# A change to a kernel

A Trainium2 kernel in raw Bass. Each change is traced through the code before it is run; then its result is given, and at the end why.

## The inputs

From the reference program:

~~~python
D_MODEL = 1024
BATCH = 1
SEQ = 256
DEPTH = 2
GRID_W = 64
CTX_LEN = 256
HEAD_DIM = 64
NA_HEADS = 8
NA_WIN_H = 8
NA_WIN_W = 16
GQA_Q_HEADS = 8
GQA_KV_HEADS = 2
GQA_REP = GQA_Q_HEADS // GQA_KV_HEADS
NA_WIDTH = NA_HEADS * HEAD_DIM
GQA_Q_WIDTH = GQA_Q_HEADS * HEAD_DIM
GQA_KV_WIDTH = GQA_KV_HEADS * HEAD_DIM
IN_SIZES = (NA_WIDTH, NA_WIDTH, NA_WIDTH, GQA_Q_WIDTH, GQA_KV_WIDTH, GQA_KV_WIDTH, D_MODEL, D_MODEL)
IN_COLS = sum(IN_SIZES)
IN_SPLITS = tuple(int(v) for v in np.cumsum(IN_SIZES)[:-1])
D_FF = -(-(8 * D_MODEL) // (3 * 256)) * 256
Q_BLOCK = 128
ROPE_THETA = 10000.0
EPS = 1e-6
SCALE = HEAD_DIM ** -0.5
CHUNK = 64
N_HEADS_FOX = 6
N_HEADS_SB = 5
N_HEADS_DSA = 5
W_FOX = N_HEADS_FOX * HEAD_DIM
W_SB = N_HEADS_SB * HEAD_DIM
W_DSA = N_HEADS_DSA * HEAD_DIM
KV_LATENT = 128
N_IDX_HEADS = 4
IDX_DIM = 64
TOPK_MAX = 256
ROPE_THETA_2 = 500000.0
ROPE_DIM = HEAD_DIM // 4
D_FF_2 = 2816
N_BRANCH = 3
_drawn_inputs = setup_inputs
def setup_inputs(seed=0):
    out = dict(first_inputs(seed))
    for name, value in second_inputs(seed + 1).items():
        if name != "x":
            out[name + "_2"] = value
    return out
def setup_inputs(seed=0):
    import zlib
    import numpy as np
    out = dict(_drawn_inputs(seed))
    spreads = {}
    factors = {'norm1': 4.241,
     'na_rpb': 4.119,
     'q_gain': 8.0,
     'k_gain': 7.967,
     'g_ffn1_2': 3.015,
     'g_kv_latent_2': 7.344,
     'g_idx_k_2': 4.015,
     'g_ffn2_2': 4.574,
     'g_final_2': 2.772}
    for name, (base, spread) in spreads.items():
        noise = np.random.default_rng([zlib.crc32(name.encode()), seed]).standard_normal(out[name].shape)
        drawn = base * np.exp(spread * noise) if base else spread * noise
        out[name] = __import__('jax').numpy.asarray(drawn.astype(out[name].dtype))
    for name, factor in factors.items():
        out[name] = (out[name] * factor).astype(out[name].dtype)
    return out
~~~

## The kernel

This version passes the check below. Parts that the changes do not touch are left out, as marked.

~~~python
import itertools
from contextlib import ExitStack
import concourse.bass as bass
import numpy as np
from concourse import mybir
F32 = mybir.dt.float32
F32R = mybir.dt.float32r
ALU = mybir.AluOpType
ACT = mybir.ActivationFunctionType
AX_X = mybir.AxisListType.X
P = 128
S = 256
D = 1024
KC = D // P
DH = 64
DEPTH = 2
GRID_W = 64
WIN_W = 16
# ... lines 19 to 27 left out
RING = 4
# ... lines 29 to 32 left out
T_BANKS = (5, 6)
V_BANK = 7
MOD_BANK, TURN_BANK = 3, 4
QI, KI, CKV = 16, 14, 15
QX, KX = 8, 11
# ... lines 38 to 44 left out
NVEC = _at
CON = {}
# ... lines 47 to 54 stand in the diff
        CON[_name] = (_block, _at, _n)
        _at += _n
    _end[_block] = _at
NCON, NTAB = _end[0], _end[2]
def constants():
    con = [np.zeros((P, n), np.float32) for n in (NCON, NTAB, NTAB)]
    def put(name, a):
        block, o, n = CON[name]
        con[block][:, o:o + n] = np.asarray(a, np.float32).reshape(P, n)
# ... lines 64 to 67 left out
    put("sum_heads", m[None] == 2 * i[None] + p[:, None] // DH)
    i, m = np.divmod(np.arange(2 * 32), 32)
    put("sum_kv", np.where(i[None] == 0, 0.5 * (m[None] < 2), m[None] == p[:, None] // DH))
# ... lines 71 to 97 stand in the diff
    k = t[None, None, :]
    start = np.clip(q % GRID_W - WIN_W // 2, 0, GRID_W - WIN_W)
    inside = (k % GRID_W >= start) & (k % GRID_W < start + WIN_W)
    put("na_mask", np.where(inside, 0.0, NEG))
# ... lines 102 to 110 left out
        self.bank, self.room, self.full, self.taken = bank, room, full, taken
# ... lines 112 to 115 left out
        self.slot, self.landed = n % RING, 0
# ... lines 117 to 120 left out
class Plan:
    def __init__(self):
# ... lines 123 to 128 stand in the diff
    def fill(self, bank, takers=1):
        f = Fill(bank, self.taken[bank], self.full[bank] + 1, self.taken[bank] + takers)
        self.full[bank], self.taken[bank] = f.full, f.taken
        return f
    def unread(self, bank, *n):
        return dict(bank=bank, room=self.taken[bank], n=n)
    def linear(self):
        self.lin += 1
        if (self.lin - 1) % LIN == self.held:
            self.lin += 1
        return self.fill((self.lin - 1) % LIN)
    def piece(self, src, length, split=True):
        p = Piece(len(self.pieces), len(self.splits) if split else None, src, length)
        self.in_slot[p.slot] += 16 * len(p.srcs)
        p.landed = self.in_slot[p.slot]
# ... lines 144 to 147 left out
    def count(self, name, n=1):
        self.counts[name] = self.counts.get(name, 0) + n
        return self.counts[name]
# ... lines 151 to 160 left out
def hybrid_kernel(nc, xt, vec_d, con_d, tables_d, rpb, w, out):
    with ExitStack() as ctx:
        def sb(name, n, kind=F32):
            return ctx.enter_context(nc.sbuf_tensor(name, [P, n], kind))
        def over(name, n, at, kind=F32R):
            return nc.alloc_sbuf_tensor_at(name, [P, n], kind, offset=at)
        def sem(name):
            return ctx.enter_context(nc.semaphore(name))
# ... lines 169 to 179 left out
        arena = sb("arena", 13824)
# ... lines 181 to 191 left out
        kvup = sb("kvup", 192)
# ... lines 193 to 195 left out
        ps = [ctx.enter_context(nc.psum_tensor(f"ps{i}", [P, 512], F32)) for i in range(8)]
# ... lines 197 to 211 left out
        hroot, turned_by = y1[:, 4 * SQ:5 * SQ], y1[:, 5 * SQ:6 * SQ]
        feat2, kc2 = arena[:, 0:4608], arena[:, 4864:5120]
# ... lines 214 to 216 left out
        hroot2, turned_by2, relu_t = arena[:, 12428:12684], arena[:, 12684:13196], arena[:, 13196:13708]
# ... lines 218 to 248 left out
        def at_T(a, c, T, o=0, n=None):
# ... lines 250 to 252 left out
        def v(name, at=0, n=1):
            return vec[:, VEC[name] + at:VEC[name] + at + n]
        def cn(name, a=0, b=None):
            block, o, n = CON[name]
            return (tables if block else con)[:, o + a:o + (n if b is None else b)]
        ident = cn("ident")
        s_tables, s_vec, s_con, s_x, s_rpb, s_kvup, s_out = (sem(n) for n in (
            "tables_landed", "vec_landed", "con_landed", "x_landed", "rpb_landed", "kvup_landed", "out_stored"))
        landed = [sem(f"slot{i}_landed") for i in range(RING)]
        mod_landed, mod_used = [sem(f"mod_piece{i}_landed") for i in range(2)], sem("mod_piece_used")
        first_landed, s_spread = [sem(f"first_mod{i}_landed") for i in range(8)], sem("spread_landed")
        summed_sel_ready, first_added, first_lo_in = sem("summed_sel_ready"), sem("first_squares_added"), sem("first_rows_in")
        mod_acc, mod_sums = sem("mod_products_added"), sem("mod_rows_summed")
        psum_full = [sem(f"psum{i}_full") for i in range(8)]
# ... lines 267 to 272 stand in the diff
        silu_done, hid_hi_ready, hid_ready = sem("silu_done"), sem("hidden_hi_ready"), sem("hidden_ready")
        two_in, two_out, gains_ready = sem("two_norms_in"), sem("two_norms_out"), sem("gains_ready")
        hsquares, hrecips, rope_ready = sem("hsquares"), sem("hrecips"), sem("rope_ready")
        na_bias_ready, sel_ready, key_twice = sem("na_bias_ready"), sem("selection_ready"), sem("index_key_twice")
        keys_swapped, odd_lo_ready = sem("keys_swapped"), sem("odd_h_lo_ready")
        exp_r, recip_r, probs_r = sem("exp_ready"), sem("recip_ready"), sem("probs_ready")
        f_x, f_ln, f_ls = sem("forget_logits"), sem("forget_ln"), sem("log_sigmoid_ready")
        relu_r, relu_used = sem("relu_ready"), sem("relu_used")
        z_abs, z_exp, z_ln, z_sp, z_a = (sem(n) for n in (
            "sb_abs_ready", "sb_exp_ready", "sb_ln_ready", "sb_softplus_ready", "sb_a_ready"))
        sig_r, mg_part, mg_full, mg_hi_ready, mg_ready = (sem(n) for n in (
            "sigmoid_ready", "merged_part", "merged_full", "merged_hi_ready", "merged_ready"))
        y_hi_ready, y_ready, pad_ready = sem("y_hi_ready"), sem("y_ready"), sem("pad_ready")
        out_ready = sem("out_ready")
        dve_chain, act_chain = sem("dve_chain"), sem("act_chain")
        plan = Plan()
        add, fill, linear, piece, count = plan.add, plan.fill, plan.linear, plan.piece, plan.count
# ... lines 290 to 308 left out
        def mod_rows(l, units):
            to_sum, to_turn, summed_by = [], [], {}
            def behind():
                for total in to_sum:
                    add("mod_sum", **total)
                turns = [add("mod_turn", l=l, j=t["j"], of=t["f"], f=fill(TURN_BANK)) for t in to_turn]
# ... lines 315 to 333 left out
        def mod_loads(l, js, bufs, after=None, src=mod_src):
# ... lines 335 to 348 left out
        def sums(T, two=False):
            direct = dict(alone=turns_of[0] % 2, sq=plan.counts["squares"]) if last_alone[0] else {}
            return dict(T=T, two=two, added=plan.counts["sq_added"], f=fill(V_BANK), n=count("norm"), **direct)
        def spread(T, two=False):
            return dict(f2=fill(T_BANKS[0]), g=fill(T_BANKS[1]) if two else None)
        def half_norm(l, which, s, stride=SQ):
# ... lines 355 to 370 left out
        def by_stream(tiles, terms, g, src, l, which, among, x_left=KC + 2):
# ... lines 372 to 403 left out
        def full_norm(T, l, which, ahead=False):
# ... lines 405 to 417 left out
        def prep(c, T, kind, g=None, s=None):
# ... lines 419 to 429 left out
        def feat(name, src, chunks, T, length=SLOT, fresh=None, norm=None, l=0):
# ... lines 431 to 445 left out
        def tok(name, src, n, length, cols, T, dst, scaled=False, n_out=None):
            ps_ = [piece(src[k], length) for k in range(n)]
            fs = [linear() if n == 1 else fill(3 + t) for t in range(T // P)]
            feats[name, 0] = fs[-1]
            add("tok", pieces=ps_, cols=cols, T=T, dst=dst, fs=fs, scaled=scaled, n=n_out or cols)
        def gate_up(src, i, T, fresh=None, norm=None, scaled=False, wide=False):
# ... lines 452 to 462 left out
        def resid(srcs, tiles, T, how, parts, g=None, nxt=None):
            pieces, tiles = [piece(s, n) for s, n in srcs], [(c, linear()) for c in tiles]
# ... lines 465 to 484 left out
        def att(g, n=1, inside=False):
            for _ in range(n):
# ... lines 487 to 499 left out
                if 3 <= i < len(steps) + 3 and steps[i - 3]["t"] == 1:
                    p = steps[i - 3]["p"]
                    p["V"] = fill(V_BANK)
                    if p["done"]:
                        g["split"].append((p, p["done"]))
                if 2 <= i < len(steps) + 2:
                    steps[i - 2]["T"] = [fill(T_BANKS[h]) for h in range(steps[i - 2]["p"]["heads"])]
                if i < len(steps) + 3:
# ... lines 508 to 516 stand in the diff
                        n=count("hnorm"), sq=[count("hsquares") for _ in chunks])
        def head_squares(hn, *which):
            for i in which:
                add("head_squares", hn=hn, i=i)
        def head_sums(hn):
            hn["f"] = fill(T_BANKS[0])
            add("head_sums", hn=hn)
        def head_spread(hn, *which):
            hn["spread"].update((i, fill(T_BANKS[i % 2])) for i in which)
            add("head_spread", hn=hn, which=which)
        def first_tiles(f):
# ... lines 528 to 535 left out
            turned = [fill(V_BANK) for _ in range(2)]
# ... lines 537 to 584 left out
        def first_block(l):
# ... lines 586 to 588 left out
            if l == 0:
                turned, first = first_tiles(f)
# ... lines 591 to 595 left out
            k = feat("gk", f[6].rearrange("p (k n) -> p k n", k=KC)[:, :, DH:DH + P], [0], SQ, length=KC * P, fresh=fresh if last else None)
            nq = [feat("naq", f[i], [2 * i, 2 * i + 1], T) for i in range(2)] if last else []
            nk = [feat("nak", f[2 + i], [2 * i, 2 * i + 1], SQ) for i in range(2)]
# ... lines 599 to 604 stand in the diff
                            y=y1[:, i * 512 + q0:i * 512 + q0 + S], causal=False, after=(feats["nav", 0],), na=8 * (l + 1),
                            bias=(lambda h, t: (2 * i + h) * 512 + t * S) if k0 == 0 else None, wide=True, done=ready(i, q0))
# ... lines 607 to 631 left out
            if l == 0:
# ... lines 633 to 658 left out
                def two_steps(last=True):
# ... lines 660 to 664 left out
                    inside = g["last"]
# ... lines 666 to 676 left out
                two_steps()
                head_sums(hn)
# ... lines 679 to 690 stand in the diff
                g2 = attention([gq_pair(i, 0, 0, SQ) for i in range(4)] + [gq_pair(i, S, S, S) for i in range(4)])
                g["steps"] += g2["steps"]
# ... lines 693 to 703 stand in the diff
                    two_steps()
                turn(unit)
                two_steps(last=False)
                plan.items[-1]["keep"] = 1
            else:
# ... lines 709 to 723 left out
                head_squares(hn, 4)
                run_all(nk[0])
# ... lines 726 to 746 stand in the diff
                for c in range(16):
                    next(gates)
                    if c % 2 == 0:
                        plan.items[-1]["keep"] = 1
# ... lines 751 to 824 left out
        def second_block(l):
# ... lines 826 to 831 left out
            def chunks(i, **kw):
                pair, src = ([(CKV, KX), (QI, QI + 1), (12, 13), (6, 7), (QX, 9), (0, 1), (2, 3), (4, 5)][i],
                             [[(0, P, cols(7, P, P)), (P, DH, cols(5, P, DH)), (P + DH, DH, key_i[:, :, 0:DH])], f[8], f[6], f[3],
                              [(0, DH, cols(4, 0, DH)), (DH, DH, cols(7, 0, DH)), (P, P, cols(4, P, P))], f[0], f[1], f[2]][i])
                return feat(f"2f{l}", src, list(pair), S, **kw)
            def fc(c):
                return feats[f"2f{l}", c]
# ... lines 839 to 846 stand in the diff
                next(tile)
                opened["p"] = plan.items[-1]["p"]
                plan.items[-1]["mids"] = {at: [(it["kind"], it) for it in its] for at, its in groups.items()}
# ... lines 850 to 855 left out
            def stick_z(*hs):
                items = []
                for h in hs:
                    zs.append(fill(S_BANKS[h % 2]))
                    items.append(add("stick_z", h=h, f=zs[-1], n=5 * l + h, after=fc(10), inside=True))
                return items
            accs = []
            def stick_acc(*hs):
# ... lines 864 to 871 stand in the diff
            head_squares(hn, 0, 1)
# ... lines 873 to 895 stand in the diff
            forget = dict(l=l, after=feats[f"vb{l}", 0], n=count("fox_ls"))
            add("fox_x", **forget)
            among(t, lambda: {12: stick_z(0, 1)})
# ... lines 899 to 978 left out
        items, splits = plan.items, plan.splits
        block = ctx.enter_context(nc.Block())
        @block.sync
        def _(sp):
            sp.dma_start(vec[:, :], vec_d).then_inc(s_vec, 16)
            for s in range(2):
                sp.dma_start(X[:, s * KC * S:(s + 1) * KC * S].rearrange("p (c t) -> p c t", c=KC), xt[s]).then_inc(s_x, 16)
            sp.dma_start(con[:, 0:CON["spread"][1]], con_d[:, 0:CON["spread"][1]]).then_inc(s_con, 16)
            def first_mod(half):
                for i in range(4):
# ... lines 989 to 994 stand in the diff
                    first_mod(1)
                    sp.dma_start(con[:, CON["spread"][1]:], con_d[:, CON["spread"][1]:]).then_inc(s_spread, 16)
                if p.n >= RING:
                    sp.wait_ge(piece_begun, p.n - RING + 2)
                for a, n, src in p.srcs:
                    dst = ring[p.slot][:, 0:p.length]
                    if len(src.shape) == 3:
# ... lines 1002 to 1007 stand in the diff
                    .then_inc(s_out, 16)
            sp.wait_ge(s_out, 64)
        @block.tensor
        def _(pe):
# ... lines 1012 to 1016 left out
            def between(st, i):
                if "unread" in st:
                    u = st["unread"]
                    if i == 0:
                        pe.wait_ge(psum_taken[u["bank"]], u["room"])
                    unread(u["n"][i], u["bank"])
            def room(f):
                if f.room:
                    pe.wait_ge(psum_taken[f.bank], f.room)
            def taken(*fs):
                for f in fs:
                    pe.wait_ge(psum_taken[f.bank], f.taken)
# ... lines 1029 to 1032 left out
            def product(fs, n, groups, fresh=None, need=None, at_col=0, mids={}, more=False, hold=False, odd=None):
# ... lines 1034 to 1036 left out
                first, at_mm = left[0], 0
                for p, terms in groups:
# ... lines 1039 to 1044 left out
                    for wpart, part, (at, hi, lo, rows, c), k in order:
# ... lines 1046 to 1050 left out
                        if fresh is not None and wpart == "hi" and k == 0:
                            pe.wait_ge(h_hi_ready if part == "hi" else h_lo_ready, fresh - KC + c + 1)
                            if part == "lo" and c % 2 and odd is not None:
                                pe.wait_ge(odd_lo_ready, odd + c // 2 + 1)
                        if need and part == "hi" and wpart == "hi" and k == 0:
# ... lines 1056 to 1062 stand in the diff
                                       hi if part == "hi" else lo, start=left[k] == first, stop=left[k] == 1)
                        left[k] -= 1
# ... lines 1065 to 1067 left out
                        else:
                            mm.then_inc(psum_full[fs[k].bank], 1)
# ... lines 1070 to 1105 left out
            def pe_sums(n):
# ... lines 1107 to 1117 left out
            def pe_spread(n):
# ... lines 1119 to 1169 left out
            def pe_first_part(st):
                p, fs, c = st["p"], st["fs"], st["c"]
# ... lines 1172 to 1239 left out
            def pe_gate_up(st):
                if "streams" in st:
                    for s, n in enumerate(st["streams"]):
                        product([st["a"], st["u"]], S, from_h(st["p"], (0, P), S, S, SQ, s * S), n["base"] + KC, at_col=s * S,
                                mids=() if s else st["mids"], more=s == 0, odd=n["odd"])
# ... lines 1245 to 1249 left out
                for i, f in enumerate((st["a"], st["u"])):
                    if st["wide"]:
                        product_wide((f,), [(st["p"], [(c * S + i * P, h_hi[:, c * SQ:(c + 1) * SQ], c) for c in range(KC)])],
                                     st["fresh"] if i == 0 else None)
                        if st["norm"]:
                            if i == 0:
                                between(st, 0)
                            (pe_sums if i == 0 else pe_spread)(st["norm"])
                        continue
                    product([f], st["T"], from_h(st["p"], (i * P,), st["T"], S), st["fresh"] if i == 0 else None)
                    if st["norm"]:
# ... lines 1261 to 1267 stand in the diff
                    pe.wait_ge(w_hi_ready, 2 * p.s + 2)
                    for wt, parts in ((w_hi[p.s % 2], (h_hi, h_lo)), (ring_lo[p.slot], (h_hi,))):
                        low = len(parts) == 1
                        if low:
                            pe.wait_ge(w_lo_ready, 2 * p.s + 2)
                        for t, f in enumerate(st["fs"]):
# ... lines 1274 to 1282 stand in the diff
                            if j == n - 1 and low:
                                mm.then_inc(psum_full[f.bank], 1)
            def pe_head_sums(st):
# ... lines 1286 to 1296 left out
                mm.then_inc(psum_full[f.bank], 1)
            def pe_head_spread(st):
# ... lines 1299 to 1305 left out
                for s in range(2):
                    for i in st["which"]:
                        parts, f, j = hn["parts"][i], hn["spread"][i], hn["strips"][i]
                        if s < len(parts):
                            at, k = parts[s]
                            a = slice(32 * j, 32 * j + 32)
                            mm = pe.matmul(ps[f.bank][:, at:at + S], cn("spread", k * P, k * P + P)[a, :], hn["root"][a, 0:S],
# ... lines 1313 to 1325 stand in the diff
                    sp_ = steps[i]
# ... lines 1327 to 1329 left out
                    if t == 0:
                        taken(*p["after"])
                        if "rope" in p:
                            pe.wait_ge(rope_ready, p["rope"])
# ... lines 1334 to 1338 left out
                    for s2 in visit:
                        for h, f in enumerate(s2["S"]):
# ... lines 1341 to 1344 left out
                            if s2 is visit[-1]:
                                mm.then_inc(psum_full[f.bank], 1)
# ... lines 1347 to 1378 left out
            def pe_merge1(st):
                T = st["T"]
                for m in range(2):
                    for b in range(2):
                        product([st["prods"][m][b]], T, [(st["pp"], [([(b * 4 + c) * S + m * P], y1_hi(4 * b + c, T),
                                                                    at_T(y1_lo, 4 * b + c, SQ, 0, T), P, 4 * b + c)
                                                                   for c in range(4)])],
                                need=(y_ready, st["y"]) if st["u"] == 0 and m == 0 else None)
# ... lines 1387 to 1412 left out
            def pe_kvup(st):
# ... lines 1414 to 1442 left out
            def pe_stick_z(st):
# ... lines 1444 to 1449 left out
                pe.matmul(ps[f.bank][:, S:384], feat2[a, k0 + P:k0 + S], feat2[a, q0 + P:q0 + S], start=True, stop=True)\
                    .then_inc(psum_full[f.bank], 1)
            def pe_stick_acc(st):
# ... lines 1453 to 1459 left out
                pe.matmul(ps[f.bank][:, S:384], cn("later"), m[:, S:384], start=True, stop=True).then_inc(psum_full[f.bank], 1)
            def pe_stick_pv(st):
                f = st["f"]
                room(f)
                for h in range(2 * st["i"], min(2 * st["i"] + 2, 5)):
# ... lines 1465 to 1468 left out
                    pe.matmul(o[:, P:S], vb2[:, h * DH:(h + 1) * DH], z[:, P:S], start=True, stop=False, skip_group_check=True)
                    mm = pe.matmul(o[:, P:S], vb2[:, 384 + h * DH:384 + (h + 1) * DH], z[:, S:384], start=False, stop=True,
                                   skip_group_check=True)
# ... lines 1472 to 1478 stand in the diff
                if st["kind"] in do and not st.get("inside"):
                    do[st["kind"]](st)
        @block.scalar
        def _(act):
            chain, split = [0], [0]
            def link(ins):
                chain[0] += 1
                ins.then_inc(act_chain, 1)
                act.wait_ge(act_chain, chain[0])
            def full(f):
                act.wait_ge(psum_full[f.bank], f.full)
            def taken(f):
                act.wait_ge(psum_taken[f.bank], f.taken)
            def ahead(p):
                while split[0] < p.ahead:
                    q = splits[split[0]]
                    split[0] += 1
                    act.wait_ge(landed[q.slot], q.landed)
# ... lines 1497 to 1508 left out
            def act_prep(d):
# ... lines 1510 to 1515 left out
                dst = sq_sum if j == 0 else sq[j % 2]
# ... lines 1517 to 1563 left out
            def act_half_chunk(st):
                n, c = st["n"], st["k"]
                l, which, s = n["l"], n["which"], n["s"]
# ... lines 1567 to 1578 left out
            def act_apply(st):
                T, m, a = st["T"], mod[st["l"]], amp[st["l"]]
                which = st["which"]
# ... lines 1582 to 1598 left out
            def act_feat(st):
# ... lines 1600 to 1605 left out
                dst = gates1(st["l"], c) if st["name"] == "gate" else at_T(
# ... lines 1607 to 1817 left out
            def taken(f):
                pool.wait_ge(psum_taken[f.bank], f.taken)
# ... lines 1820 to 1855 left out
                    pool.tensor_tensor(b, b, cn("na_mask"), ALU.add).then_inc(na_bias_ready, 1)
# ... lines 1857 to 1908 left out
        def _(dve):
            chain, split = [0], [0]
            def link(ins):
                chain[0] += 1
                ins.then_inc(dve_chain, 1)
                dve.wait_ge(dve_chain, chain[0])
            def full(f):
                dve.wait_ge(psum_full[f.bank], f.full)
            def taken(f):
                dve.wait_ge(psum_taken[f.bank], f.taken)
# ... lines 1919 to 2096 left out
            def scaled(st, c):
                T, f = st["T"], st["f2"]
                ins = dve.tensor_tensor(by_s(normed(st, c), T), xt_of(c, T), by_s(ps[f.bank], T), ALU.mult)
# ... lines 2100 to 2111 left out
                    dve.tensor_tensor(at_T(h_lo, c, st["T"]), normed(st, c), plain(at_T(h_hi, c, st["T"])), ALU.subtract)\
                        .then_inc(h_lo_ready, 1)
            def dve_feat(st):
# ... lines 2115 to 2121 left out
                dst = gates2(c) if gate else feat2[:, c * S:(c + 1) * S]
                full(f)
                if not gate and (c < 3 or 6 <= c < 9 or 12 <= c < 15):
                    ins = dve.scalar_tensor_tensor(dst, ps[f.bank][:, 0:S], SCALE, row[:, 0:S], ALU.mult, ALU.mult)
                else:
                    ins = dve.tensor_tensor(dst, ps[f.bank][:, 0:S], row[:, 0:S], ALU.mult)
# ... lines 2128 to 2179 left out
            def dve_x_scaled(st):
                dve.wait_ge(h_hi_ready, st["base"])
                dve.wait_ge(squares, st["squares"])
                for c in st["chunks"]:
                    ins = dve.scalar_tensor_tensor(xs(c, 0), xs(c, 0), v("final_norm", c), row[:, S:2 * S], ALU.mult, ALU.mult)
                link(ins)
            def dve_resid(st):
                def low(d):
# ... lines 2188 to 2213 left out
                for c, f in st["tiles"]:
                    full(f)
                    if st["how"] == "plain":
                        ins = dve.tensor_tensor(xs(c, 0), xs(c, 0), ps[f.bank][:, 0:S], ALU.add)
                    else:
                        l, g = st["g"]
                        for s in range(T // S) if st.get("s") is None else (st["s"],):
                            o, a = 2 * (g + c) + s, s * S if st.get("s") is None else 0
                            ins = dve.scalar_tensor_tensor(xs(c, s), ps[f.bank][:, a:a + S], mod[l][:, o:o + 1], xs(c, s),
# ... lines 2223 to 2232 left out
            def dve_head_spread(st):
                hn = st["hn"]
                for i in st["which"]:
                    f = hn["spread"][i]
                    buf, at, T, gain, _ = hn["chunks"][i]
                    full(f)
                    a = hn["low"][i]
                    c = buf[a:P, at:at + T]
# ... lines 2241 to 2257 stand in the diff
                    o = p["bias"](h, t)
                    if not p["wide"]:
# ... lines 2260 to 2262 left out
                def softmax_in(i):
# ... lines 2264 to 2272 left out
                    for h, f in enumerate(sp_["S"]):
                        full(f)
                        if i >= 2 and h < steps[i - 2]["p"]["heads"]:
                            dve.wait_ge(psum_full[T_BANKS[h]], steps[i - 2]["T"][h].full)
# ... lines 2277 to 2338 left out
            def dve_merge2(st):
# ... lines 2340 to 2342 left out
                for b, f in enumerate(st["fs"]):
                    full(f)
                    dve.wait_ge(sig_r, st["sig"] - 2 + b)
                    dve.tensor_tensor(merged(b, m), ps[f.bank][:, 0:S], gates2(8 * b + m), ALU.mult).then_inc(psum_taken[f.bank], 1)
# ... lines 2347 to 2349 left out
            def dve_fox_x(st):
# ... lines 2351 to 2354 left out
                                  v("b_forget", 6 * st["l"], 6).unsqueeze(1).broadcast_to((P, 2, 6)), ALU.add).then_inc(f_x, 1)
# ... lines 2356 to 2361 stand in the diff
                    ins = dve.memset(y2[DH:P, c * S:(c + 1) * S], 0.0)
                ins.then_inc(pad_ready, 1)
            def dve_fox_bias(st):
# ... lines 2365 to 2367 left out
                dve.tensor_tensor(bias_t[:, o:o + P], cn("causal", 0, P), ps[f.bank][:, 0:P], ALU.subtract)
                dve.tensor_tensor(bias_t[:, o + S:o + 2 * S], cn("causal", S, 2 * S), ps[f.bank][:, 0:S], ALU.subtract)\
                    .then_inc(psum_taken[f.bank], 1)
            def dve_index(st):
# ... lines 2372 to 2374 left out
                for h, f, n in zip(st["hs"], st["fs"], st["n"]):
# ... lines 2376 to 2378 left out
                    if h:
                        dve.wait_ge(relu_used, n - 1)
                        ins = dve.scalar_tensor_tensor(sc, rl, iw, sc, ALU.mult, ALU.add)
# ... lines 2382 to 2391 left out
            def dve_index_caps(st):
                by_t(lambda t, o: dve.tensor_tensor(score[:, o], score[:, o], cn("adm_cap", o.start, o.stop), ALU.min))
# ... lines 2394 to 2396 left out
            def dve_index_end(st):
                by_t(lambda t, o: dve.tensor_scalar(sel_bias[:, o], score[:, o], 0.5 * TAKEN, NEG, ALU.is_gt, ALU.mult))
                for t in range(2):
                    o = slice(t * S, t * S + (t + 1) * P)
                    ins = dve.tensor_tensor(sel_bias[:, o], sel_bias[:, o], cn("adm_cap", o.start, o.stop), ALU.min)
# ... lines 2402 to 2405 left out
                dve.tensor_tensor(logits[:, h * 384:(h + 1) * 384], ps[f.bank][:, 0:384], cn("strict"), ALU.add)\
# ... lines 2407 to 2418 left out
            def dve_end(st):
# ... lines 2420 to 2422 left out
                for c in range(KC):
                    dve.scalar_tensor_tensor(arena[:, c * S:(c + 1) * S], xs(c, 0), v("g_final", c), ps[f.bank][:, 0:S],
                                             ALU.mult, ALU.mult).then_inc(out_ready, 1)
            do = dict(first_squares=dve_first_squares, first_norm=dve_first_norm, first_scaled=dve_first_scaled, first_row=dve_first_row, first_turn=dve_first_turn, first_split=dve_first_split, first_rows=dve_first_rows,
# ... lines 2427 to 2433 stand in the diff
                if st["kind"] in do:
                    do[st["kind"]](st)
def layout(inputs):
# ... lines 2437 to 2478 left out
    kv = a["w_kv_up_2"]
# ... lines 2480 to 2530 left out
~~~

## The check

Each version is built for the chip and then run in the instruction-level simulator with its race detector on. The run must end, and the outputs must be finite and agree with the reference within bounds. A version can fail by a data race, a semaphore race, a deadlock, NaN or inf, wrong values, a read of memory that it has not written, or a refusal by the build. The simulator fills memory that was never written with NaN and refuses most reads of bytes that still belong to an earlier tile. The race detector takes semaphore waits and drains, with what follows from them, as order. Queue order serves between TensorE's matmuls and transposes, except in the row-tile case below; on another engine it does not order a compute instruction's write after an earlier compute instruction's read, whatever the distance. It also counts as data races, when nothing orders them, two engines on one PSUM bank and 32-partition quadrant, reads included; two matmuls from different row tiles of one tiling mode into one bank and quadrant; and two Pool instructions in which different Q7 cores both read or both write the same 16 partitions, the cores being counted from each operand's start partition. A wait on an engine's compute instruction covers its earlier compute instructions. Most reads of SBUF or PSUM bytes last written under another tensor's name are refused, padding included.

## Change 1, to the kernel above

~~~diff
--- before.py
+++ after.py
@@ -47,8 +47,8 @@
 _end = {}
 for _block, _names in (
         (0, (("ident", P), ("sum_heads", 4 * 32), ("sum_kv", 2 * 32), ("row_sel", 8), ("vec_sel", 64), ("spread", 4 * P))),
-        (1, (("rot1", P), ("cos1", S), ("sin1", S), ("na_mask", 2 * S))),
-        (2, (("rot2", P), ("cos2", S), ("sin2", S), ("causal", 2 * S), ("strict", 384), ("adm_cap", 2 * S),
+        (1, (("cos1", S), ("sin1", S), ("na_mask", 2 * S))),
+        (2, (("cos2", S), ("sin2", S), ("causal", 2 * S), ("strict", 384), ("adm_cap", 2 * S),
              ("tri", 2 * S), ("later", P)))):
     _at = 0
     for _name, _n in _names:
@@ -71,27 +71,20 @@
     put("row_sel", p[:, None] == 32 * (np.arange(8)[None] // 2) + np.arange(8)[None] % 2)
     put("vec_sel", np.broadcast_to(np.arange(64) % 32 == np.arange(64) // 32, (P, 64)))
     put("spread", p[:, None] % 32 == np.arange(4 * P)[None] // DH)
-    rot = np.zeros((P, P))
-    rot[p[1::2], p[0::2]] = -1
-    rot[p[0::2], p[1::2]] = 1
-    put("rot1", rot)
     f = np.float32
     inv = f(10000.0) ** (-np.arange(0, 32, 2, dtype=f) / f(32))
     ang = np.concatenate([(t // GRID_W).astype(f)[:, None] * inv, (t % GRID_W).astype(f)[:, None] * inv], 1)
     pair = (p % DH) // 2
     put("cos1", np.cos(ang).T[pair])
-    put("sin1", np.sin(ang).T[pair])
-    rot = np.zeros((P, P))
+    put("sin1", np.sin(ang).T[pair] * np.where(p % 2, 1, -1)[:, None])
     cos, sin = np.ones((P, S)), np.zeros((P, S))
     inv = f(500000.0) ** (-np.arange(0, 16, 2, dtype=f) / f(16))
     ang = (t.astype(f)[:, None] * inv[None]).T
     for h in range(2):
         for i in range(8):
             a, b = h * DH + i, h * DH + 8 + i
-            rot[b, a], rot[a, b] = -1, 1
             cos[a] = cos[b] = np.cos(ang[i])
-            sin[a] = sin[b] = np.sin(ang[i])
-    put("rot2", rot)
+            sin[a], sin[b] = -np.sin(ang[i]), np.sin(ang[i])
     put("cos2", cos)
     put("sin2", sin)
     q = (np.arange(2)[None, :, None] * P + p[:, None, None])
@@ -123,6 +116,7 @@
         self.items, self.pieces, self.splits = [], [], []
         self.full, self.taken, self.lin, self.counts = [0] * 8, [0] * 8, 0, {}
         self.in_slot, self.held = [0] * RING, None
+        self.swaps = {}
     def add(self, kind, **kw):
         self.items.append(dict(kind=kind, **kw))
         return self.items[-1]
@@ -267,6 +261,7 @@
         psum_taken = [sem(f"psum{i}_taken") for i in range(8)]
         piece_begun, w_hi_ready, w_lo_ready = sem("piece_begun"), sem("w_hi_ready"), sem("w_lo_ready")
         setup, silu_c_ready, amp_ready = sem("setup"), sem("silu_c_ready"), sem("amp_ready")
+        s_swap = [sem(f"rope_rows{i}_swapped") for i in range(2)]
         x_done, squares, sq_added, rstd_ready = (sem(n) for n in ("x_done", "squares", "squares_added", "rstd_ready"))
         h_hi_ready, h_lo_ready, norm_y, norm_full = (sem(n) for n in ("h_hi_ready", "h_lo_ready", "norm_y", "norm_full"))
         half_out, gate_in, hid_in = sem("half_copied"), sem("gate_scaled"), sem("hidden_in")
@@ -508,9 +503,18 @@
                     g["last"] = add("att", steps=steps, i=i, inside=inside)
                 if g["behind"]:
                     y_splits(split)
-        def rope(chunks, block, need=(), inside=False, bank=None):
-            return add("rope", block=block, need=need, tb=turned_by if block == 1 else turned_by2, inside=inside,
-                       chunks=[(b, a, low, fill(T_BANKS[i % 2] if bank is None else bank) if bank or not inside else linear(), count("rope")) for i, (b, a, low) in enumerate(chunks)])
+        def swap(chunk, block, need):
+            buf, at, low = chunk
+            n = count("swap")
+            moves = 2 if block == 1 or low else 4
+            t = dict(buf=buf, at=at, low=low, block=block, need=need, n=n, tb=turned_by if block == 1 else turned_by2,
+                     landed=count(f"swap_landed{n % 2}", 16 * moves))
+            plan.swaps.setdefault(len(plan.pieces) + 2, []).append(t)
+            return t
+        def rope(*turns):
+            for t in turns:
+                count("rope")
+                add("rope", t=t)
         def head_norm(chunks, root, kv=False, low=(0,) * 5):
             parts = [[(s * S, s + 2 * (i == 4)) for s in range(c[2] // S)] for i, c in enumerate(chunks)]
             return dict(chunks=chunks, kv=kv, root=root, low=low, rows=min(P, 32 * len(chunks)), strips=(0, 1, 2, 3, 1), parts=parts, spread={},
@@ -599,6 +603,8 @@
             def norm_chunks():
                 return [(gk, 0, SQ, v("k_gain", l), feats["gk", 0])] + [(gq, c * SQ, T, q_gain[:, l:l + 1], feats["gq", c]) for c in range(4)]
             ropes = [(gk, 0, 0)] + [(gq, c * SQ, 0) for c in range(4)]
+            def swaps(*which):
+                return [swap(ropes[i], 1, hn["spread"][i]) for i in which]
             def na_pair(i, q0, k0, nk):
                 return dict(q=naq[:, i * 512 + q0:i * 512 + q0 + S], k=nak[:, i * 512 + k0:i * 512 + k0 + nk], nk=nk, heads=2,
                             v=lambda c, h: nav[:, (k0 // P + c) * 512 + (2 * i + h) * DH:(k0 // P + c) * 512 + (2 * i + h + 1) * DH],
@@ -679,12 +685,14 @@
                 some(unit, 2)
                 two_steps()
                 head_spread(hn, 0, 1)
+                turned = swaps(0, 1)
                 some(unit, 2)
                 two_steps()
                 head_spread(hn, 2, 3)
                 some(unit, 2)
                 two_steps(last=False)
-                rope(ropes[:2], 1, need=(hn["spread"][1],))
+                rope(*turned)
+                turned = swaps(2, 3)
                 add("keys_swap", n=1)
                 turn(unit)
                 unit = held_unit(2)
@@ -693,11 +701,12 @@
                 two_steps()
                 some(unit, 2)
                 head_spread(hn, 4)
-                rope(ropes[2:3], 1, need=(hn["spread"][2],), bank=T_BANKS[1])
+                rope(turned[0])
+                turned += swaps(4)
                 two_steps(last=False)
-                rope(ropes[3:4], 1, need=(hn["spread"][3],))
+                rope(turned[1])
                 two_steps()
-                rope(ropes[4:5], 1, need=(hn["spread"][4],))
+                rope(turned[2])
                 for _ in range(3):
                     some(unit, 2)
                     two_steps(last=False)
@@ -726,21 +735,25 @@
                 head_sums(hn)
                 next(nk[1])
                 head_spread(hn, 0, 1)
+                turned = swaps(0, 1)
                 g = attention([dict(na_pair(0, 0, 0, SQ), after=(feats["naq", 0], feats["nak", 0]))])
                 att(g)
                 run_all(nk[1])
                 head_spread(hn, 2, 3)
+                rope(*turned)
                 vals = values()
                 att(g)
+                turned = swaps(2, 3)
                 head_spread(hn, 4)
                 spread4 = plan.items[-1]
                 spread4["inside"] = True
                 next(vals)
                 plan.items[-1]["mids"] = {12: ("head_spread", spread4)}
-                among = {4 + 8 * i: rope([r], 1, need=(hn["spread"][i],), inside=True) for i, r in enumerate(ropes)}
+                rope(*turned)
+                turned = swaps(4)
                 tok("nav", w["w_nav"][l], 2, SLOT, 512, SQ, nav)
-                plan.items[-1]["mids"] = among
                 next(vals)
+                rope(*turned)
                 add("keys_swap", n=plan.counts["rope"] - 4)
                 g["steps"] += attention([na_pair(i, 0, 0, SQ) for i in range(1, 4)] + [gq_pair(i, 0, 0, SQ) for i in range(4)])["steps"]
                 att(g)
@@ -839,8 +852,8 @@
             def index(t, *hs):
                 return add("index", t=t, hs=hs, after=key_turned, twice=plan.counts["key_twice"], fs=[fill(T_BANKS[h % 2]) for h in hs],
                            n=[count("relu") for _ in hs], inside=True)
-            def turned(chunk, bank, *need):
-                return rope([chunk], 2, need=need, inside=True, bank=T_BANKS[bank])
+            def rows_of(c, low=0):
+                return (feat2, c * S, low)
             def among(tile, make):
                 opened = add("ahead", p=None)
                 groups = make()
@@ -864,8 +877,11 @@
                 for h in hs:
                     accs.append(fill(T_BANKS[h % 2]))
                     add("stick_acc", h=h, f=accs[-1], n=5 * l + h)
+            if l == 0:
+                add("swap_clear")
             run_all(chunks(0, fresh=plan.counts["h"], norm=defer()), chunks(1))
             add("y2_pad", after=fc(QI + 1))
+            turned_i = [swap(rows_of(QI + i), 2, fc(QI + i)) for i in range(2)]
             tok(f"vb{l}", w["vb2"][l], 2, 4 * 384, 384, S, vb2, scaled=True, n_out=330)
             add("kvup_load", l=l, before=kv_last[0])
             hn = head_norm([(feat2, CKV * S, S, v("g_kv", l), fc(CKV)), (feat2, KX * S, S, v("g_idx", l), fc(KX))], hroot2, True, (0, DH))
@@ -873,23 +889,34 @@
             t = chunks(2)
             next(t)
             head_sums(hn)
-            among(t, lambda: {10: [turned((feat2, QI * S, 0), 0, fc(QI))], 18: [turned((feat2, (QI + 1) * S, 0), 1, fc(QI + 1))]})
+            rope(turned_i[0])
+            turned_12 = swap(rows_of(12), 2, fc(12))
+            next(t)
+            rope(turned_i[1])
+            turned_13 = swap(rows_of(13), 2, fc(13))
             run_all(t)
             t = chunks(3)
             next(t)
+            rope(turned_12)
             head_spread(hn, 0, 1)
-            among(t, lambda: {13: [turned((feat2, 12 * S, 0), 1, fc(12))], 20: [turned((feat2, 13 * S, 0), 0, fc(13))]})
+            turned_key = swap(rows_of(KX, DH), 2, hn["spread"][1])
+            next(t)
+            rope(turned_13)
             run_all(t)
             t = chunks(4)
             kv = [fill(b) for b in (T_BANKS[0], T_BANKS[1], V_BANK)]
             kv_last[0] = kv[-1]
-            among(t, lambda: {8: [add("kvup", l=l, fs=kv, need=hn["spread"][1], inside=True)],
-                              16: [turned((feat2, KX * S, DH), 0, hn["spread"][1])]})
+            among(t, lambda: {8: [add("kvup", l=l, fs=kv, need=hn["spread"][1], inside=True)]})
+            rope(turned_key)
+            turned_c = swap((kc2, 0, 0), 2, kv[0])
             key_turned = plan.counts["rope"]
             add("key_twice", n=key_turned, k=count("key_twice"))
-            among(t, lambda: {8: [turned((kc2, 0, 0), 1, kv[0])], 16: [turned((feat2, QX * S, DH), 0, fc(QX))]})
+            next(t)
+            rope(turned_c)
+            turned_q = swap(rows_of(QX, DH), 2, fc(QX))
             run_all(t)
             among(feat(f"2f{l}", [(0, P, cols(5, 0, P))], [10], S, length=KC * P), lambda: {6: [index(0, 0, 1)], 16: [index(0, 2, 3)]})
+            rope(turned_q)
             t = chunks(5)
             among(t, lambda: {6: [index(1, 0, 1)], 16: [index(1, 2, 3)]})
             add("index_caps")
@@ -989,6 +1016,18 @@
                     sp.dma_start(first_mod_in[4 * half + i].rearrange("p (u n) -> p u n", u=4),
                                  first_src(half, i // 2, i % 2))\
                         .then_inc(first_landed[4 * half + i], 16)
+            def swap_rows(t):
+                sp.wait_ge(psum_taken[t["need"].bank], t["need"].taken)
+                if t["n"] > 2:
+                    sp.wait_ge(rope_ready, t["n"] - 2)
+                src, dst = t["buf"][:, t["at"]:t["at"] + S], t["tb"][:, t["n"] % 2 * S:(t["n"] % 2 + 1) * S]
+                if t["block"] == 1:
+                    for a in range(2):
+                        sp.dma_start(dst[a:P:2, :], src[1 - a:P:2, :]).then_inc(s_swap[t["n"] % 2], 16)
+                    return
+                for h in range(t["low"], P, DH):
+                    for a, b in ((0, 8), (8, 0)):
+                        sp.dma_start(dst[h + a:h + a + 8, :], src[h + b:h + b + 8, :]).then_inc(s_swap[t["n"] % 2], 16)
             first_mod(0)
             for p in plan.pieces:
                 if p.n == 2:
@@ -1002,6 +1041,8 @@
                         u = src.shape[1]
                         dst = dst.rearrange("p (u n) -> p u n", u=u)[:, :, a:a + src.shape[2]]
                     sp.dma_start(dst, src).then_inc(landed[p.slot], 16)
+                for t in plan.swaps.get(p.n, ()):
+                    swap_rows(t)
             for k in range(4):
                 sp.wait_ge(out_ready, 2 * k + 2)
                 sp.dma_start(out[:, 2 * k:2 * k + 2, :], arena[:, 2 * k * S:(2 * k + 2) * S].rearrange("p (c t) -> p c t", c=2))\
@@ -1056,7 +1097,7 @@
                             pe.wait_ge(need[0], need[1] + c + 1)
                         if at_mm in mids:
                             for what, it in mids[at_mm] if isinstance(mids[at_mm], list) else [mids[at_mm]]:
-                                dict(sums=pe_sums, spread=pe_spread, att=pe_att, head_spread=pe_head_spread, rope=pe_rope, kvup=pe_kvup,
+                                dict(sums=pe_sums, spread=pe_spread, att=pe_att, head_spread=pe_head_spread, kvup=pe_kvup,
                                      index=pe_index, stick_z=pe_stick_z, unread=lambda u: between(dict(unread=u), 0))[what](it)
                         at_mm += 1
                         mm = pe.matmul(ps[fs[k].bank][:, at_col:at_col + n], (hi_w if wpart == "hi" else lo_w)[0:rows, at[k]:at[k] + P],
@@ -1261,7 +1302,7 @@
                         (pe_sums if i == 0 else pe_spread)(st["norm"])
             def pe_tok(st):
                 T, cols, n = st["T"], st["cols"], len(st["pieces"])
-                per, at_mm, mids = KC // n, 0, st.get("mids", {})
+                per = KC // n
                 for j, p in enumerate(st["pieces"]):
                     for f in st["fs"] if j == 0 else ():
                         room(f)
@@ -1274,9 +1315,6 @@
                             for i in range(per):
                                 c, at = j * per + i, i * cols
                                 for part in parts:
-                                    if at_mm in mids:
-                                        pe_rope(mids[at_mm])
-                                    at_mm += 1
                                     mm = pe.matmul(ps[f.bank][:, 0:st["n"]], at_T(part, c, T, t * P, P), wt[:, at:at + st["n"]],
                                                    start=c == 0 and part is h_hi and not low, stop=c == KC - 1 and low)
                                     run(p, mm)
@@ -1313,13 +1351,6 @@
                                            start=True, stop=True, skip_group_check=True)
                             if s == len(parts) - 1:
                                 mm.then_inc(psum_full[f.bank], 1)
-            def pe_rope(st):
-                pe.wait_ge(s_tables, 16 * st["block"])
-                taken(*st["need"])
-                for buf, at, low, f, _ in st["chunks"]:
-                    room(f)
-                    pe.matmul(ps[f.bank][low:P, 0:S], cn(f"rot{st['block']}")[low:P, low:P], buf[low:P, at:at + S], start=True, stop=True)\
-                        .then_inc(psum_full[f.bank], 1)
             def pe_att(st):
                 steps, at = st["steps"], st["i"]
                 def scores(i):
@@ -1472,7 +1503,7 @@
                 mm.then_inc(psum_full[f.bank], 1)
             do = dict(first_norm=pe_first_norm, first_mod=pe_first_mod, first_turn=pe_first_turn, first_part=pe_first_part,
                       half_row=pe_half_row, norm=pe_norm, norm_row=pe_norm, end=pe_norm, mod=pe_mod, mod_sum=pe_mod_sum, gv=pe_gv, mod_turn=pe_mod_turn, feat=pe_feat, gate_up=pe_gate_up, tok=pe_tok,
-                      head_sums=pe_head_sums, head_spread=pe_head_spread, rope=pe_rope, att=pe_att, merge1=pe_merge1,
+                      head_sums=pe_head_sums, head_spread=pe_head_spread, att=pe_att, merge1=pe_merge1,
                       merge2=pe_merge2, resid=pe_resid, kvup=pe_kvup, fox_bias=pe_fox_bias, index=pe_index, stick_z=pe_stick_z,
                       stick_acc=pe_stick_acc, stick_pv=pe_stick_pv)
             for st in items:
@@ -2241,17 +2272,15 @@
                     dve.scalar_tensor_tensor(c, c, gain[a:P, :], ps[f.bank][a:P, 0:T], ALU.mult, ALU.mult)\
                         .then_inc(psum_taken[f.bank], 1)
             def dve_rope(st):
-                b = st["block"]
+                t = st["t"]
+                low, b = t["low"], t["block"]
                 dve.wait_ge(s_tables, 16 * b)
-                for f in st["need"]:
-                    taken(f)
-                for buf, at, low, f, n in st["chunks"]:
-                    c, t = buf[low:P, at:at + S], st["tb"][low:P, n % 2 * S:(n % 2 + 1) * S]
-                    full(f)
-                    dve.tensor_tensor(t, ps[f.bank][low:P, 0:S], cn(f"sin{b}")[low:P, :], ALU.mult).then_inc(psum_taken[f.bank], 1)
-                    link(dve.tensor_tensor(c, c, cn(f"cos{b}")[low:P, :], ALU.mult))
-                    taken(f)
-                    dve.tensor_tensor(c, c, t, ALU.add).then_inc(rope_ready, 1)
+                taken(t["need"])
+                dve.wait_ge(s_swap[t["n"] % 2], t["landed"])
+                c, r = t["buf"][low:P, t["at"]:t["at"] + S], t["tb"][low:P, t["n"] % 2 * S:(t["n"] % 2 + 1) * S]
+                link(dve.tensor_tensor(r, r, cn(f"sin{b}")[low:P, :], ALU.mult))
+                link(dve.tensor_tensor(c, c, cn(f"cos{b}")[low:P, :], ALU.mult))
+                dve.tensor_tensor(c, c, r, ALU.add).then_inc(rope_ready, 1)
             def dve_att(st):
                 steps, at = st["steps"], st["i"]
                 def bias_of(p, h, t, nk):
@@ -2356,6 +2385,8 @@
             def dve_fox_ls(st):
                 dve.wait_ge(f_ln, st["n"])
                 dve.scalar_tensor_tensor(ls, small[:, 0:12], 0.0, small[:, 12:24], ALU.min, ALU.subtract).then_inc(f_ls, 1)
+            def dve_swap_clear(st):
+                dve.memset(turned_by2, 0.0)
             def dve_y2_pad(st):
                 full(st["after"])
                 for c in (5, 8):
@@ -2427,7 +2458,7 @@
                       mod=dve_mod, mod_acc=dve_mod_acc, mod_sum=dve_mod_sum, mod_turn=dve_mod_turn, amp=dve_amp, half_row=dve_half_row, half_recip=dve_half_row, half_chunk=dve_half_chunk, norm=dve_norm, norm_row=dve_norm_row, apply=dve_apply, ahead=dve_ahead, ahead_lo=dve_ahead, feat=dve_feat, tok=dve_tok, gate_up=dve_gate_up,
                       hidden=dve_hidden, x_scaled=dve_x_scaled, resid=dve_resid, head_sums=dve_head_sums,
                       head_spread=dve_head_spread, rope=dve_rope, att=dve_att, y_split=dve_y_split, merge1=dve_merge1,
-                      merge2=dve_merge2, y2_pad=dve_y2_pad, fox_x=dve_fox_x, fox_ls=dve_fox_ls, fox_bias=dve_fox_bias, index=dve_index, index_caps=dve_index_caps,
+                      merge2=dve_merge2, swap_clear=dve_swap_clear, y2_pad=dve_y2_pad, fox_x=dve_fox_x, fox_ls=dve_fox_ls, fox_bias=dve_fox_bias, index=dve_index, index_caps=dve_index_caps,
                       index_round=dve_index_round, index_end=dve_index_end, stick_z=dve_stick_z, stick_ln=dve_stick_ln,
                       stick_acc=dve_stick_acc, end=dve_end)
             for st in items:
~~~

### Trace

1. The hunks, in order.
- Constants: `rot1` and `rot2` leave blocks 1 and 2; the sign moves into `sin1`, `sin2`.
- `Plan` gains `swaps`; two semaphores `s_swap[0..1]` are added.
- `swap()` is new: counts `swap`, `swap_landed{n%2}`, files the turn under piece `len(plan.pieces) + 2`. `rope()` no longer fills a PSUM bank.
- `first_block`: `swaps(...)` follow `head_spread`; the `mids` of `tok("nav")` go.
- `second_block`: `swap_clear` for `l == 0`; eight swaps on `feat2`/`kc2`; some `among(t, ...)` become `next(t)`.
- SP: `swap_rows` issues SBUF-to-SBUF DMAs into `tb`, after the piece DMA.
- PE: `pe_rope` and its dispatch go.
- DVE: `dve_rope` waits on `s_swap`, multiplies `r` in place; `dve_swap_clear` memsets `turned_by2`.

2. Arithmetic. Old `rot1`: `rot[odd, even] = -1` with out = lhsT.T @ rhs gives out[even] = -x[odd], out[odd] = +x[even]. New: a = 0 copies `src[1:P:2]` to `dst[0:P:2]`, and `sin1` carries -1 on even partitions. The two agree. Block 2: old out[a] = -x[b], out[b] = x[a]; new `dst[h:h+8] <- src[h+8:h+16]`, `sin[a] = -sin`. These agree as well. Rows h+16..h+63 of `r` are never copied and meet `sin2 = 0`, so they must be finite, which is the task of the memset.

3. Tables. `NTAB = _end[2]` drops by 128, from 2816 to 2688. Block 1 ends at 256 + 256 + 512 = 1024, well inside. `cn` takes its offsets from `CON`. The allocation of `tables` is left out.

4. Semaphore counts. Block 1: `moves = 2`, the loop over `a` issues 2 DMAs, 32. Block 2 with `low = 0`: h = 0, 64, two each, 4 DMAs, 64 = 16·4. With `low = DH`: h = 64 only, 2 DMAs, 32. Swap 1 lands at `s_swap[1] = 32`, swap 2 at `s_swap[0] = 32`, swap 3 at `s_swap[1] = 64`. Can swap n+2's increments meet rope n's wait? `sp.wait_ge(rope_ready, t["n"] - 2)` holds swap n+2 until rope n has incremented, which is behind `dve.wait_ge(s_swap[...], t["landed"])`. One swap is in flight per semaphore and the wait is on its full total.

5. Do rope numbers match swap numbers? First block, first branch: swaps 0,1; ropes; swaps 2,3; rope 2; swap 4; ropes 3, 4. Second branch: the same order 0..4. Second block swaps: QI, QI+1, 12, 13, KX, kc2, QX, which is seven and corrects step 1's eight. Ropes: QI, QI+1, 12, 13, key, c, q. `rope_ready` reaching n therefore means rope n is done, and slot reuse of `tb` is closed by that wait.

6. Source reads. The DMA waits `psum_taken[need.bank] >= need.taken`; `dve_head_spread` increments it on the instruction writing `c`. Rope's later in-place write of `c` follows the `s_swap` wait, so the DMA's read has finished. `swap(rows_of(12), 2, fc(12))` is planned after the first `next(t)` of `chunks(2)`, and `fc(13)` after the second; whether `feats` holds them by then lies in `feat`, left out. In `chunks(2)` and `chunks(3)` the old code made one `next(t)` plus one in `among`, so two calls were already available.

7. Legality. `dst[a:P:2, :]` steps two partitions in dim 0. The Trainium skill, "DMA: Bandwidth & Descriptors", says the partition comes from dim 0 and warns only about later dims stepping partitions; here the step sits in dim 0. The dtypes of `gk` and `gq` are left out, so a cast on an SP DMA cannot be tested. In `dve_rope` all SBUF inputs start at partition `low`.

8. Deadlock through SP order? A swap filed at K+2, K = pieces at plan time, is issued after piece K+2, whose DMA waits `piece_begun >= K`, met by pieces planned before the swap. The swap then waits on `need`, planned earlier, and on rope n-2. That rope must not need a piece beyond K+2. In the first branch swaps 2,3 are planned after ropes 0,1, and swap 4 after rope 2. In the second block `turned_12` follows `rope(turned_i[0])`, `turned_13` follows `rope(turned_i[1])`, `turned_key` follows `rope(turned_12)`, `turned_c` follows both `rope(turned_13)` and `rope(turned_key)`, `turned_q` follows `rope(turned_c)`. Every awaited item precedes its swap in plan order and needs no piece beyond K+2. No cycle shows.

9. The memset. `dve.memset(turned_by2, 0.0)` has no `then_inc`. Is it ordered before the swap DMAs? `swap_clear` precedes `chunks(0)`, `chunks(1)`; the first block-2 swap waits on `fc(QI)`. The printed `dve_feat` writes `feat2` on DVE after the memset, and a wait on an engine's compute instruction covers its earlier compute instructions. The line attaching the `psum_taken` increment is left out. On that reading the memset is ordered before the DMAs, and through `s_swap` before the rope.

10. What precedes the memset? `turned_by2 = arena[:, 12684:13196]`. Formerly its first write came after `full(f)` of a matmul behind `taken(*need)`, deep in the second block. Now the write comes right before `chunks(0)` of `second_block(0)` and `dve_swap_clear` has no wait at all. The arena has 13824 columns and line 167 defines `over(...)` for overlays; the first block's buffers may well lie over these columns. Any earlier read by DVE itself is not ordered by queue position, and a read by PE or ACT needs a wait DVE has already passed. The memset is covered only by what DVE has waited on before it, such as `full(f)` in `dve_resid`, which covers earlier matmuls and, through a following `link`, earlier DVE work. The layout and those waits are left out, so this stays a possibility.

11. First write of `turned_by = y1[:, 5*SQ:6*SQ]`. The writer moves from DVE to an SP DMA. Swaps 1 and 2 have no rope wait, only `need`, a DVE instruction after the head-norm chain. In the first branch attention steps run alongside and write `y1[:, i*512+q0:...]`; with i ≤ 3 the columns lie below 5·SQ. Later `gq_pair` outputs wait on `rope`. For layer 1, swap 6 waits rope 4 and `need`, which follows layer 0's merge through PE order. Nothing printed opens a gap.

12. Removed waits. `pe_rope` held `s_tables`, `taken(need)` and `room(f)`. Matmuls on `tri` and `later` in block 2 relied on `pe.wait_ge(s_tables, 32)`. They may still inherit it: `index` waits on `key_turned`, a `rope_ready` count behind `dve.wait_ge(s_tables, 16 * b)`, and index items precede `stick_acc`. The dropped `linear()` fills only shift bank rotation. `keys_swap` with `n = rope - 4` still names the `gk` rope.

13. Weighing. Signs, counts, slot reuse and SP order close on printed lines. The riskiest new access is the swap DMA into `tb`, closed by the `psum_taken` and `rope_ready` waits. The unwaited memset of step 10 is an open possibility of a data race, and the stepped DMA a smaller one of refusal; neither follows from printed lines. The forecast is a pass, narrowly.

Verdict before the run: it passes the check (chance of passing: 47 in 100).

### Result

The version passed the check. It also gave the right result on a Trainium2 chip.

## Why change 1 passed

A near version read memory that it had not written, or went out of bounds:

~~~text
RuntimeError: Attempt to read data for sbuf tensor arena (id: 16) accessed memory that's potentially conflicting with
  - y1_lo_56 (line 160, 
~~~

From that version to this one:

~~~diff
--- before.py
+++ after.py
@@ -878,4 +878,6 @@
                     accs.append(fill(T_BANKS[h % 2]))
                     add("stick_acc", h=h, f=accs[-1], n=5 * l + h)
+            if l == 0:
+                add("swap_clear")
             run_all(chunks(0, fresh=plan.counts["h"], norm=defer()), chunks(1))
             add("y2_pad", after=fc(QI + 1))
@@ -2384,4 +2386,6 @@
                 dve.wait_ge(f_ln, st["n"])
                 dve.scalar_tensor_tensor(ls, small[:, 0:12], 0.0, small[:, 12:24], ALU.min, ALU.subtract).then_inc(f_ls, 1)
+            def dve_swap_clear(st):
+                dve.memset(turned_by2, 0.0)
             def dve_y2_pad(st):
                 full(st["after"])
@@ -2455,5 +2459,5 @@
                       hidden=dve_hidden, x_scaled=dve_x_scaled, resid=dve_resid, head_sums=dve_head_sums,
                       head_spread=dve_head_spread, rope=dve_rope, att=dve_att, y_split=dve_y_split, merge1=dve_merge1,
-                      merge2=dve_merge2, y2_pad=dve_y2_pad, fox_x=dve_fox_x, fox_ls=dve_fox_ls, fox_bias=dve_fox_bias, index=dve_index, index_caps=dve_index_caps,
+                      merge2=dve_merge2, swap_clear=dve_swap_clear, y2_pad=dve_y2_pad, fox_x=dve_fox_x, fox_ls=dve_fox_ls, fox_bias=dve_fox_bias, index=dve_index, index_caps=dve_index_caps,
                       index_round=dve_index_round, index_end=dve_index_end, stick_z=dve_stick_z, stick_ln=dve_stick_ln,
                       stick_acc=dve_stick_acc, end=dve_end)
~~~

The weak place is `r` in `dve_rope`. The old code wrote `tb[low:P, ...]` whole from PSUM before reading it. Now `link(dve.tensor_tensor(r, r, cn(f"sin{b}")[low:P, :], ALU.mult))` reads all of `low:P`. The block-2 DMAs in `swap_rows` write 16 rows per head only: partitions 0–15 and 64–79 for `low = 0`, so 96 of 128 are untouched. Block 1 is safe, since its two stepped DMAs cover every partition.

`turned_by2` is `arena[:, 12684:13196]`, two slots of 256 columns. The near version's message names a read of `arena` conflicting with `y1_lo_56`. It names no instruction; this multiply is the likely reader. The deciding rule comes from the check and the message: most reads of SBUF bytes last written under another tensor's name are refused, this multiply's included, even where `sin2` is zero.

`dve.memset(turned_by2, 0.0)`, planned by `add("swap_clear")` and registered in `do`, writes both slots under `arena`. The memset has no `then_inc`. It is likely ordered by the first swap's wait on `psum_taken` for `fc(QI)`, followed by the rope's `s_swap` wait; that increment's line is left out. The uncopied rows stay zero under the in-place multiply, and `l == 0` alone proved enough.

The near version on a chip: not run. Finite leftovers times zero would vanish; NaN or inf would not.

The trace in hindsight. The forecast was right. Steps 2 and 9 carried it: uncopied rows, and a memset ordered ahead of the swaps. Step 2 gave finiteness as the memset's task, whereas the near run shows ownership under `arena`; step 13 listed the memset as a hazard only.

False: step 1, "eight swaps", is seven, as step 5 corrected. Step 3, "from 2816 to 2688", is 2688 to 2560. Step 10, "line 167 defines `over(...)`", is line 165 of the printed kernel; line 167 defines `sem`.

Steps 6, 8, 9, 10 and 12 rested on left-out lines; step 11's column bound was a guess. The simulator pass settles step 10's race: this version has none reported. The build and the chip run settle step 7's stepped DMA.

To carry over. When a full-tile write into a scratch buffer is replaced by DMAs that cover some partitions, compare the rows written with the rows the next instruction reads. Check that the remainder is first written under the reader's tensor name, even where a zero table cancels it.
